# A change to a kernel

A Trainium2 kernel in Tile for eight cores. Each change is traced through the code before it is run; then its result is given, and at the end why.

## The inputs

From the reference program:

~~~python
D_MODEL = 2048
BATCH = 1
SEQ = 512
DEPTH = 1
SGU_WIDTH = D_MODEL
SGU_GROUPS = 8
SGU_GROUP_DIM = SGU_WIDTH // SGU_GROUPS
SGU_CHUNK = 128
GLA_HEADS = 4
GLA_KEY_WIDTH = D_MODEL // 2
GLA_VALUE_WIDTH = D_MODEL
GLA_HEAD_K = GLA_KEY_WIDTH // GLA_HEADS
GLA_HEAD_V = GLA_VALUE_WIDTH // GLA_HEADS
GLA_GATE_RANK = 16
GLA_GATE_TEMP = 16.0
GLA_CHUNK = 64
PEER_HEADS = 8
PEER_N_KEYS = 128
PEER_N_EXPERTS = PEER_N_KEYS * PEER_N_KEYS
PEER_QUERY_DIM = 256
PEER_HALF = PEER_QUERY_DIM // 2
PEER_TOPK = 16
PEER_TOKEN_BLOCK = 64
EPS = 1e-6
IN_SPLIT_SIZES = (SGU_WIDTH, SGU_WIDTH,
                  GLA_KEY_WIDTH, GLA_KEY_WIDTH,
                  GLA_VALUE_WIDTH, GLA_VALUE_WIDTH,
                  GLA_GATE_RANK,
                  D_MODEL, D_MODEL)
IN_WIDTH = sum(IN_SPLIT_SIZES)
kernel_name = "hybrid_sgu_gla_peer_block"
_drawn_inputs = setup_float32
def setup_float32(seed: int = 0) -> dict:
    key = jax.random.key(0)
    ks = jax.random.split(key, 20)
    f32 = jnp.float32
    L, D = DEPTH, D_MODEL
    def nrm(k, shape, scale):
        return jax.random.normal(k, shape, f32) * scale
    return {
        "x": jax.random.normal(ks[0], (BATCH, SEQ, D), f32),
        "g_mix": 1.0 + nrm(ks[1], (L, D), 0.02),
        "w_in": nrm(ks[2], (L, D, IN_WIDTH), D ** -0.5),
        "w_s": nrm(ks[3], (L, SGU_GROUPS, SGU_CHUNK, SGU_CHUNK), SGU_CHUNK ** -0.5),
        "b_s": 1.0 + nrm(ks[4], (L, SGU_GROUPS, SGU_CHUNK), 0.02),
        "ln_v_g": 1.0 + nrm(ks[5], (L, SGU_WIDTH), 0.02),
        "ln_v_b": nrm(ks[6], (L, SGU_WIDTH), 0.02),
        "w_alpha_up": nrm(ks[7], (L, GLA_GATE_RANK, GLA_KEY_WIDTH), GLA_GATE_RANK ** -0.5),
        "b_alpha": nrm(ks[8], (L, GLA_KEY_WIDTH), 0.02),
        "gla_norm_g": 1.0 + nrm(ks[9], (L, GLA_HEAD_V), 0.02),
        "w_branch_a": nrm(ks[10], (L, SGU_WIDTH, D), SGU_WIDTH ** -0.5),
        "w_branch_b": nrm(ks[11], (L, GLA_VALUE_WIDTH, D), GLA_VALUE_WIDTH ** -0.5),
        "w_out": nrm(ks[12], (L, D, D), D ** -0.5),
        "g_ffn": 1.0 + nrm(ks[13], (L, D), 0.02),
        "w_query": nrm(ks[14], (L, D, PEER_HEADS * PEER_QUERY_DIM), D ** -0.5),
        "sub_keys": nrm(ks[15], (L, PEER_HEADS, 2, PEER_N_KEYS, PEER_HALF), PEER_HALF ** -0.5),
        "expert_u": nrm(ks[16], (L, PEER_N_EXPERTS, D), D ** -0.5),
        "expert_v": nrm(ks[17], (L, PEER_N_EXPERTS, D), D ** -0.5),
        "g_final": 1.0 + nrm(ks[18], (D,), 0.02),
    }
def setup_float32(seed=0):
    import zlib
    import numpy as np
    out = dict(_drawn_inputs(seed))
    spreads = {}
    factors = {'g_mix': 3.481,
     'b_s': 8.0,
     'ln_v_g': 8.0,
     'ln_v_b': 8.0,
     'b_alpha': 8.0,
     'gla_norm_g': 8.0,
     'g_ffn': 8.0,
     'w_query': 6.018,
     'sub_keys': 6.024,
     'expert_u': 6.629,
     'expert_v': 5.993,
     'g_final': 2.841}
    for name, (base, spread) in spreads.items():
        noise = np.random.default_rng([zlib.crc32(name.encode()), seed]).standard_normal(out[name].shape)
        drawn = base * np.exp(spread * noise) if base else spread * noise
        out[name] = __import__('jax').numpy.asarray(drawn.astype(out[name].dtype))
    for name, factor in factors.items():
        out[name] = (out[name] * factor).astype(out[name].dtype)
    return out
def setup_inputs():
    return {k: jnp.asarray(v).astype(jnp.bfloat16) for k, v in setup_float32(0).items()}
~~~

## The kernel

This version passes the check below. Parts that the changes do not touch are left out, as marked.

~~~python
import random
from concourse import mybir
import concourse.bass as bass
from concourse.masks import make_identity
F32 = mybir.dt.float32
F16 = mybir.dt.float16
BF = mybir.dt.bfloat16
U32 = mybir.dt.uint32
ACT = mybir.ActivationFunctionType
ALU = mybir.AluOpType
AX = mybir.AxisListType
ALL = ("core_a", "core_b", "hbm")
GROUPS = [list(range(8))]
EPS = 1e-6
def input_shard_spec():
    return {
        "w_s": (None, ALL, None, None),
        "b_s": (None, ALL, None),
        "ln_v_g": (None, ALL),
        "ln_v_b": (None, ALL),
        "w_alpha_up": (None, None, ("core_a", "core_b")),
        "b_alpha": (None, ("core_a", "core_b")),
        "gla_norm_g": (None, "hbm"),
        "w_branch_a": (None, None, ALL),
        "w_branch_b": (None, None, ALL),
        "w_out": (None, None, ALL),
        "g_ffn": (None, ALL),
        "w_query": (None, None, ALL),
        "sub_keys": (None, ALL, None, None, None),
        "expert_u": (None, ALL, None),
        "expert_v": (None, ALL, None),
    }
PLAN = {
    "Ee": (2, 1, 1.5),
    "Ed": (4, 1, 1.5),
    "Ec": (2, 1, 1.5),
    "xt": (16, 0, 0),
    "xgT": (16, 0, 4),
    "junk": (4, 0, 0),
    "wqk": (8, 0, 1),
    "qkl": (2, 0, 1),
    "qkg": (16, 1, 1.4),
    "wal": (0.5, 0, 1),
    "wvav": (16, 0, 1.9),
    "wrau": (16, 1, 3),
    "wg": (16, 1, 4),
    "wab": (16, 2, 5),
    "wow": (8, 4.4, 6),
    "wq": (8, 6, 7),
# ... lines 50 to 145 left out
def _place_in(order):
    off, placed = {}, []
    for n, (kb, a, b) in order:
        size = (int(kb * 1024) + 31) // 32 * 32
        for c in [0] + sorted(o + s for o, s, _, _ in placed):
            if all(c + size <= o or o + s <= c or b < a2 or b2 < a for o, s, a2, b2 in placed):
                off[n] = c
                placed.append((c, size, a, b))
                break
    return off, max(o + s for o, s, _, _ in placed)
def _place(plan):
    rng = random.Random(1)
    best = None
    for trial in range(150):
        w = 0.0 if trial == 0 else 1.0
        order = sorted(plan.items(), key=lambda t: (-t[1][0] * (1 + w * rng.random()), t[1][1]))
        got = _place_in(order)
        if best is None or got[1] < best[1]:
            best = got
    return best
def kernel(tc, ins, outs):
    nc = tc.nc
    off, total = _place(PLAN)
    with (
        tc.sbuf_pool(name="cst", bufs=1) as cp,
        tc.sbuf_pool(name="big", bufs=1) as bp,
        tc.psum_pool(name="mm", bufs=4) as pmm,
        tc.psum_pool(name="tr", bufs=2) as ptr,
        tc.psum_pool(name="ms", bufs=2) as pms,
    ):
        _body(tc, nc, ins, outs[0], off, cp, bp, pmm, ptr, pms)
def _pad(shape, dt):
    n = 512 if dt == F32 else 1024
    for d in shape[2:]:
        n //= d
    return [128, n] + list(shape[2:])
class _InOrder:
    def __init__(self, tc, engine):
        self._tc, self._engine, self._last = tc, engine, None
    def __getattr__(self, name):
        call = getattr(self._engine, name)
        def issue(*args, **kw):
            one = call(*args, **kw)
            if self._last is not None:
                self._tc.add_manual_dep(
                    one.ins, self._last, mybir.DependencyInfo(mybir.DependencyClass.NoSync, mybir.DependencyReason.DATA), reason="issue order"
                )
            self._last = one.ins.name
            return one
        return issue
def _body(tc, nc, ins, out, off, cp, bp, pmm, ptr, pms):
    V, S, T, Y = (_InOrder(tc, e) for e in (nc.vector, nc.scalar, nc.tensor, nc.sync))
    P = nc.gpsimd
    def big(name, shape, dt):
        return bp.tile(list(shape), dt, name=name, offset=off[name])
    def cst(name, shape, dt):
        return cp.tile(list(shape), dt, name=name)
    def mm_ps(shape=(128, 512)):
        return pmm.tile(list(shape), F32, name="mmp", padded_shape=_pad(shape, F32))
    def ms_ps(shape, dt=F32):
        return pms.tile(list(shape), dt, name="msp", padded_shape=_pad(shape, dt))
    def tr_ps(shape, dt):
        return ptr.tile(list(shape), dt, name="trp", padded_shape=_pad(shape, dt))
    def act(out_, in_, func, **kw):
        return S.activation(out=out_, in_=in_, func=func, **kw)
    def tt(eng, out_, a, b, op):
        return eng.tensor_tensor(out=out_, in0=a, in1=b, op=op)
    def stt(out_, a, s, b, op0, op1, **kw):
        return V.scalar_tensor_tensor(out=out_, in0=a, scalar=s, in1=b, op0=op0, op1=op1, **kw)
    def ts(eng, out_, a, s1, op0, s2=None, op1=None):
        if op1 is None:
            return eng.tensor_scalar(out=out_, in0=a, scalar1=s1, scalar2=None, op0=op0)
        return eng.tensor_scalar(out=out_, in0=a, scalar1=s1, scalar2=s2, op0=op0, op1=op1)
    def after(one, prev):
        tc.add_manual_dep(one.ins, prev.ins.name, mybir.DependencyInfo(mybir.DependencyClass.NoSync, mybir.DependencyReason.DATA), reason="issue order")
    def gather(dst, src, pat, sizes=None):
        with tc.collective(replica_groups=GROUPS, shared_outs=[dst], sems=1) as cc:
            (rv,) = cc.sems
            inc = cc.remote_dma_broadcast_einops(dst, src, remote_sem=rv, repeat=pat, sizes=sizes)
            cc.wait_inc(rv, inc, acquire=[dst])
    def alltoall(dst, src, pat, sizes=None):
        with tc.collective(replica_groups=GROUPS, shared_outs=[dst], sems=1) as cc:
            (rv,) = cc.sems
            inc = cc.remote_dma_broadcast_einops(dst, src, remote_sem=rv, rearrange=pat, sizes=sizes)
            cc.wait_inc(rv, inc, acquire=[dst])
    def behind(one, prev):
        tc.add_manual_dep(one.ins, prev.ins.name, mybir.DependencyInfo(mybir.DependencyClass.Sync, mybir.DependencyReason.DATA), reason="load order")
    pid = nc.partition_id()
    xt = big("xt", (128, 4, 2048), BF)
    xsrc = ins["x"][0].rearrange("(a p) d -> p a d", p=128)
    w_in = ins["w_in"][0].rearrange("(a p) n -> p a n", p=128)
    wqk = big("wqk", (128, 16, 256), BF)
    gmr = cst("gmr", (16, 128), BF)
    S.dma_start(out=gmr[:], in_=ins["g_mix"][0].rearrange("(a p) -> a p", p=128))
    wup = cst("wup", (16, 256), BF)
    S.dma_start(out=wup[:], in_=ins["w_alpha_up"][0])
    ba_b = cst("ba_b", (2, 128), BF)
    S.dma_start(out=ba_b[:], in_=ins["b_alpha"][0].rearrange("(a p) -> a p", p=128))
    def load_x(c):
        Y.dma_start(out=xt[:, :, c * 512:(c + 1) * 512], in_=xsrc[:, :, c * 512:(c + 1) * 512])
    def load_qk(c):
        ks = slice(c * 4, c * 4 + 4)
        Y.dma_start(out=wqk[:, ks, 0:128], in_=w_in[:, ks, bass.ds(4096 + pid * 128, 128)])
        Y.dma_start(out=wqk[:, ks, 128:256], in_=w_in[:, ks, bass.ds(5120 + pid * 128, 128)])
    for load, c in ((load_x, 0), (load_qk, 0), (load_x, 1), (load_qk, 1), (load_x, 2), (load_x, 3), (load_qk, 2), (load_qk, 3)):
        load(c)
    wal = big("wal", (128, 16, 16), BF)
    Y.dma_start(out=wal[:], in_=w_in[:, :, 10240:10256])
    wvav = big("wvav", (128, 16, 512), BF)
    for c in range(2):
        ks = slice(c * 8, c * 8 + 8)
        Y.dma_start(out=wvav[:, ks, 0:256], in_=w_in[:, ks, bass.ds(6144 + pid * 256, 256)])
        Y.dma_start(out=wvav[:, ks, 256:512], in_=w_in[:, ks, bass.ds(2048 + pid * 256, 256)])
    gng = cst("gng", (128, 256), BF)
    Y.dma_start(out=gng[:], in_=ins["gla_norm_g"][0:1, :].partition_broadcast(128))
    lng = cst("lng", (128, 256), BF)
    Y.dma_start(out=lng[:], in_=ins["ln_v_g"][0:1, :].partition_broadcast(128))
    lnb = cst("lnb", (128, 256), BF)
    Y.dma_start(out=lnb[:], in_=ins["ln_v_b"][0:1, :].partition_broadcast(128))
    wsr = cst("wsr", (128, 128), BF)
    Y.dma_start(out=wsr[:], in_=ins["w_s"][0, 0])
    bsr = cst("bsr", (1, 128), BF)
    Y.dma_start(out=bsr[:], in_=ins["b_s"][0])
    idb = cst("idb", (128, 128), BF)
    make_identity(nc, idb[:])
    idh = cst("idh", (128, 128), F16)
    V.tensor_copy(idh[:], idb[:])
    idf = cst("idf", (128, 128), F32)
    V.tensor_copy(idf[:], idb[:])
    id2 = cst("id2", (128, 128), BF)
    ts(V, id2[:], idb[:], 2.0, ALU.mult)
    onesf = cst("onesf", (128, 128), F32)
    V.memset(onesf[:], 1.0)
    onesb = cst("onesb", (128, 1), BF)
    V.memset(onesb[:], 1.0)
    onesh = cst("onesh", (128, 128), F16)
    V.memset(onesh[:], 1.0)
    epsc = cst("epsc", (128, 1), F32)
# ... lines 284 to 286 left out
    iota = cst("iota", (128, 128), F16)
    P.iota(iota[:], pattern=[[1, 128]], base=0, channel_multiplier=0, allow_small_or_imprecise_dtypes=True)
    iot16 = cst("iot16", (128, 16), F16)
    P.iota(iot16[:], pattern=[[1, 16]], base=0, channel_multiplier=0, allow_small_or_imprecise_dtypes=True)
    msk = cst("msk", (128, 128), F32)
    P.affine_select(out=msk[:], in_=onesf[:], pattern=[[1, 128]], compare_op=ALU.is_ge, fill=0.0, base=0, channel_multiplier=-1)
    V.memset(msk[0:64, 64:128], 0.0)
    bones = cst("bones", (128, 128), F32)
# ... lines 295 to 299 left out
    V.memset(rmask[:, :, 0:1], 0.0)
    gmp = ms_ps((128, 16), BF)
    T.transpose(gmp[:], gmr[:], idb[0:16, 0:16])
    gmix = cst("gmix", (128, 16), F32)
# ... lines 304 to 306 left out
    def rows_up(c):
        tp = tr_ps((128, 2, 512), BF)
        for j in range(2):
            k = 2 * c + j
            for i in range(4):
                T.transpose(tp[:, j, i * 128:(i + 1) * 128], xt[:, i, k * 128:(k + 1) * 128], idb[:])
        for j in range(2):
            k = 2 * c + j
            ts(V, xgT[:, k], tp[:, j], gmix[:, k:k + 1], ALU.mult)
    def qk_up(c):
        for k in range(2 * c, 2 * c + 2):
            for n in range(2):
                T.matmul(qkp[n][:], lhsT=wqk[:, k, n * 128:(n + 1) * 128], rhs=xgT[:, k], start=(k == 0), stop=(k == 15))
# ... lines 320 to 333 left out
    ssx = cst("ssx", (128, 4), F32)
    V.tensor_reduce(out=ssx[:], in_=ssp4[:], axis=AX.X, op=ALU.add)
    rsx = cst("rsx", (128, 4), F32)
    ts(V, ssx[:], ssx[:], 1.0 / 2048, ALU.mult, EPS, ALU.add)
    tt(P, rsx[:], ssx[:], negh[:], ALU.pow)
    hrsx = cst("hrsx", (128, 4), F32)
    ts(V, hrsx[:], rsx[:], 0.5, ALU.mult)
    rbc = cst("rbc", (128, 512), F32)
    bap = ms_ps((128, 2), BF)
    T.transpose(bap[:], ba_b[:], idb[0:2, 0:2])
    ba = cst("ba", (128, 2), F32)
    V.tensor_copy(ba[:], bap[:])
    qkl = big("qkl", (128, 2, 512), F16)
    qkg = big("qkg", (128, 8, 2, 512), F16)
    alp = ms_ps((16, 64))
    mine = bass.ds(nc.tensor.partition_id() * 64, 64)
    for k in range(16):
        T.matmul(alp[:], lhsT=wal[:, k], rhs=xgT[:, k, mine], start=(k == 0), stop=(k == 15))
    all_ = cst("all_", (16, 64), F32)
    ts(V, qkl[:, 0], qkp[0][:], 1.0 / 64, ALU.mult)
    act(qkl[:, 1], qkp[1][:], ACT.Copy, scale=1.0 / 64)
    V.tensor_copy(all_[:], alp[:])
    alg = cst("alg", (16, 8, 64), F32)
    with tc.collective(replica_groups=GROUPS, shared_outs=[alg[:], qkg[:]], sems=2) as cc:
        inc0 = cc.remote_dma_broadcast_einops(alg[:], all_[:], remote_sem=cc.sems[0], repeat="R p f -> S p R f")
        inc1 = cc.remote_dma_broadcast_einops(qkg[:], qkl[:], remote_sem=cc.sems[1], repeat="R p a f -> S p R a f")
        cc.wait_inc(cc.sems[0], inc0, acquire=[alg[:]])
        cc.wait_inc(cc.sems[1], inc1, acquire=[qkg[:]])
    ps = ms_ps((128, 512))
    for i in range(4):
        dg = cst(f"dga{i}", (128, 128), F32)
        ts(V, dg[:], idf[:], rsx[:, i:i + 1], ALU.mult)
        T.matmul(ps[:, i * 128:(i + 1) * 128], lhsT=onesf[:], rhs=dg[:], start=True, stop=True)
    V.tensor_copy(rbc[:], ps[:])
    alT = cst("alT", (16, 512), F16)
    got1 = tt(V, alT[:], alg[:].rearrange("p r f -> p (r f)"), rbc[0:16], ALU.mult)
    lam = big("lam", (128, 2, 512), F32)
    lamn = big("lamn", (128, 2, 512), F32)
    Bc = big("Bc", (128, 8, 128), F32)
    pvv = []
    def v_tile(i):
        ps = mm_ps()
        for k in range(16):
            T.matmul(ps[:], lhsT=xgT[:, k, i * 128:(i + 1) * 128], rhs=wvav[:, k], start=(k == 0), stop=(k == 15))
            if i == 0 and k in (7, 9):
                log_gate((k - 7) // 2)
        return ps
    def log_gate(d):
        zp = ms_ps((128, 512))
        T.matmul(zp[:], lhsT=wup[:, d * 128:(d + 1) * 128], rhs=alT[:], start=True, stop=True)
        act(lam[:, d], zp[:], ACT.Abs, bias=ba[:, d:d + 1])
        ts(V, lamn[:, d], zp[:], ba[:, d:d + 1], ALU.add, 0.0, ALU.min)
    pvv.append(v_tile(0))
    act(lam[:], lam[:], ACT.Exp, scale=-1.0)
    act(lam[:], lam[:], ACT.Ln, bias=1.0)
    pv = nc.vector.partition_id()
    pair = bass.ds((pv // 2) * 2, 2)
    qf = big("qf", (128, 8, 128), F16)
    kf = big("kf", (128, 8, 128), F16)
    rb2 = rbc[:].unsqueeze(1).to_broadcast([128, 2, 512])
    for d in range(2):
        tt(V, lamn[:, d], lamn[:, d], lam[:, d], ALU.subtract)
        V.tensor_tensor_scan(out=Bc[:, 4 * d:4 * d + 4].rearrange("p a b -> p (a b)"),
                             data0=rmask[:].rearrange("p a b -> p (a b)"), data1=lamn[:, d],
                             initial=0.0, op0=ALU.mult, op1=ALU.add)
    SC = 1.0 / 16
    Ea = big("Ea", (128, 8, 128), F32)
# ... lines 401 to 414 left out
    act(Eb[:, :, 64:128], Ee[:], ACT.Exp, scale=-SC)
    stt(qf[:].rearrange("p (d i) t -> p d (i t)", d=2), qkg[:, pair, 0], 4.0, rb2, ALU.mult, ALU.mult)
    stt(kf[:].rearrange("p (d i) t -> p d (i t)", d=2), qkg[:, pair, 1], 64.0, rb2, ALU.mult, ALU.mult)
    tt(P, Ec[:], Bc[:, :, 63:64].to_broadcast([128, 8, 64]), Bc[:, :, 0:64], ALU.subtract)
    tt(P, Ed[:], Bc[:, :, 127:128].to_broadcast([128, 8, 128]), Bc[:], ALU.subtract)
    act(Ee[:], Ee[:], ACT.Exp, scale=SC)
    act(Ec[:], Ec[:], ACT.Exp, scale=SC)
    act(Ed[:], Ed[:], ACT.Exp, scale=SC)
    tt(V, kinv[:], kf[:], Eb[:], ALU.mult)
    tt(V, qd64[:, :, 0:64], qf[:, :, 0:64], Ea[:, :, 0:64], ALU.mult)
    V.tensor_copy(dec[:], Ea[:, :, 127:128])
    tt(V, qd64[:, :, 64:128], qf[:, :, 64:128], Ee[:], ALU.mult)
    tt(V, ke128[:], kf[:], Ed[:], ALU.mult)
    tt(P, ke64[:], kf[:, :, 0:64], Ec[:], ALU.mult)
    wrau = big("wrau", (128, 16, 512), BF)
    behind(Y.dma_start(out=wrau[:, :, 0:256], in_=w_in[:, :, bass.ds(8192 + pid * 256, 256)]), got1)
    behind(Y.dma_start(out=wrau[:, :, 256:512], in_=w_in[:, :, bass.ds(pid * 256, 256)]), got1)
    wg = big("wg", (128, 16, 512), BF)
    behind(Y.dma_start(out=wg[:, :, 0:256], in_=w_in[:, :, bass.ds(10256 + pid * 256, 256)]), got1)
    behind(Y.dma_start(out=wg[:, :, 256:512], in_=w_in[:, :, bass.ds(12304 + pid * 256, 256)]), got1)
    vv = big("v", (128, 4, 256), F16)
    gv = big("gv", (128, 4, 256), F32)
    bst = cst("bst", (128, 4, 6), F32)
    mv = cst("mv", (128, 4, 2), F32)
    for i in range(4):
        ps = pvv[0] if i == 0 else v_tile(i)
        act(vv[:, i], ps[:, 0:256], ACT.Copy, scale=rsx[:, i:i + 1])
        act(gv[:, i], ps[:, 256:512], ACT.Gelu, scale=rsx[:, i:i + 1])
        if i == 1:
            act(q64h[:], qd64[:, :, 64:128], ACT.Copy)
        V.bn_stats(out=bst[:, i], in_=gv[:, i])
        V.bn_aggr(out=mv[:, i], in_=bst[:, i])
    bsp = ms_ps((128, 2), BF)
    T.transpose(bsp[:, 0:1], bsr[:], idb[0:1, 0:1])
    bs = cst("bs", (128, 1), F32)
    V.tensor_copy(bs[:], bsp[:, 0:1])
    wsp = ms_ps((128, 128), BF)
    T.transpose(wsp[:], wsr[:], idb[:])
    wsc = cst("wsc", (128, 128), BF)
    V.tensor_copy(wsc[:], wsp[:])
# ... lines 455 to 457 left out
    us = [None] * 16
    usrc = ins["expert_u"][0]
    def stage_u(j0, j1, prev=None):
        for j in range(j0, j1):
            us[j] = big(f"us{j}", (128, 2048), BF)
            ld = Y.dma_start(out=us[j][:], in_=usrc[j * 128:(j + 1) * 128, :])
            if prev is not None:
                behind(ld, prev)
    def turn_u(j0, j1):
        for e in range(j0, j1):
# ... lines 468 to 470 left out
            for hf in range(2):
                if hf == 0:
                    tp = pmm.tile([128, 8, 128], BF, name="mmp", padded_shape=_pad((128, 8, 128), BF))
                else:
                    tp = tr_ps((128, 8, 128), BF)
                for d in range(8):
                    dd = hf * 8 + d
                    T.transpose(tp[:, d], us[e][:, dd * 128:(dd + 1) * 128], idb[:])
                dst = ut[q][:, hf * 8:hf * 8 + 8, j * 128:(j + 1) * 128]
                if hf == 0:
                    act(dst, tp[:], ACT.Copy)
                else:
                    V.tensor_copy(dst, tp[:])
    lst = cst("lst", (128, 4, 2), F32)
# ... lines 485 to 496 left out
    vln = big("vln", (128, 4, 256), F16)
    def norm_a():
        got = V.tensor_reduce(out=lsr[:].rearrange("p a b -> p (a b)"), in_=lsg[:].rearrange("p r f -> p f r"), axis=AX.X, op=ALU.add)
        behind(Y.dma_start(out=wab[:, 0], in_=ins["w_branch_a"][0].rearrange("(a p) n -> p a n", p=128)), got)
        behind(Y.dma_start(out=wab[:, 1], in_=ins["w_branch_b"][0].rearrange("(a p) n -> p a n", p=128)), got)
        stage_u(0, 6, got)
        ts(V, lsr[:], lsr[:], 0.125, ALU.mult)
        V.tensor_copy(lmu[:], lsr[:, :, 0])
        tt(V, lvr[:], lmu[:], lmu[:], ALU.mult)
        tt(V, lvr[:], lsr[:, :, 1], lvr[:], ALU.subtract)
        ts(V, lvr[:], lvr[:], EPS, ALU.add)
        tt(P, lrs[:], lvr[:], negh[:], ALU.pow)
    def norm_b():
        stt(lms[:], lmu[:], -1.0, lrs[:], ALU.mult, ALU.mult)
        for i in range(4):
            act(vl[:, i], gv[:, i], ACT.Identity, scale=lrs[:, i:i + 1], bias=lms[:, i:i + 1])
    def norm_c(i):
        tt(V, vl[:, i:i + 2], vl[:, i:i + 2], lng[:].unsqueeze(1).to_broadcast([128, 2, 256]), ALU.mult)
        tt(V, vln[:, i:i + 2], vl[:, i:i + 2], lnb[:].unsqueeze(1).to_broadcast([128, 2, 256]), ALU.add)
    keT = big("keT", (128, 4, 256), F16)
    of = big("of", (128, 4, 256), F32)
# ... lines 518 to 522 left out
    def gla_keys(i):
        tp = tr_ps((128, 256), F16)
        for d in range(2):
            T.transpose(tp[:, d * 128:(d + 1) * 128], ke128[:, 4 * d + i], idh[:])
        act(keT[:, i], tp[:], ACT.Copy)
    def gla_att(i):
        ap_ = ms_ps((128, 256))
        for d in range(2):
            T.matmul(ap_[:, 0:128], lhsT=kinv[:, 4 * d + i], rhs=qd64[:, 4 * d + i], start=(d == 0), stop=(d == 1))
        for d in range(2):
            T.matmul(ap_[0:64, 128:192], lhsT=ke64[:, 4 * d + i], rhs=q64h[:, 4 * d + i], start=(d == 0), stop=(d == 1))
        tt(V, attm[:, i], ap_[:, 0:128], msk[:], ALU.mult)
        V.tensor_copy(attm[0:64, i, 64:128], ap_[0:64, 128:192])
    def gla_state(i):
        sp_ = ms_ps((128, 512))
        for d in range(2):
            T.matmul(sp_[:, d * 256:(d + 1) * 256], lhsT=keT[:, i, d * 128:(d + 1) * 128], rhs=vv[:, i], start=True, stop=True)
        for d in range(2):
            if i == 0:
                V.tensor_copy(St[:, d], sp_[:, d * 256:(d + 1) * 256])
            else:
                stt(St[:, d], St[:, d], dec[:, 4 * d + i], sp_[:, d * 256:(d + 1) * 256], ALU.mult, ALU.add)
        V.tensor_copy(Sh[:, i % 2], St[:])
    def gla_out(i):
        op_ = ms_ps((128, 256))
        T.matmul(op_[:], lhsT=attm[:, i], rhs=vv[:, i], start=True, stop=(i == 0))
        if i > 0:
            for d in range(2):
                T.matmul(op_[:], lhsT=q128[:, 4 * d + i], rhs=Sh[:, (i - 1) % 2, d], start=False, stop=(d == 1))
        act(of[:, i], op_[:], ACT.Copy)
        act(jnk2[:], op_[:], ACT.Square, accum_out=oss[:, i:i + 1])
    tt(V, q128[:], qf[:], Ea[:], ALU.mult)
    steps = [(gla_keys, 0), (gla_keys, 1), (gla_keys, 2), (gla_att, 0), (gla_state, 0), (gla_att, 1), (gla_out, 0), (gla_att, 2),
             (gla_state, 1), (gla_out, 1), (gla_att, 3), (gla_state, 2), (gla_out, 2), (gla_out, 3)]
    def out_stats():
        osr = cst("osr", (128, 4), F32)
        osp = osg[:, pair, :]
        V.tensor_copy(osr[:].unsqueeze(1), osp[:, 0:1])
        tt(V, osr[:].unsqueeze(1), osr[:].unsqueeze(1), osp[:, 1:2], ALU.add)
        ts(V, osr[:], osr[:], 1.0 / 512, ALU.mult, EPS, ALU.add)
        ors = cst("ors", (128, 4), F32)
        tt(P, ors[:], osr[:], negh[:], ALU.pow)
        tt(V, ors[:], ors[:], hrsx[:], ALU.mult)
        return ors
    gu = big("gu", (128, 4, 256), F32)
    sr = big("sr", (128, 4, 256), F32)
    sgu = big("sgu", (128, 4, 256), F16)
    sgT = big("sguT", (128, 2, 512), F16)
    og = big("og", (128, 4, 256), F16)
    ogT = big("ogT", (128, 2, 512), F16)
    def spatial(i):
        ps = ms_ps((128, 256))
        T.matmul(ps[:], lhsT=wsT[:], rhs=vln[:, i], start=True, stop=True)
        stt(sgu[:, i], ps[:], bs[:, 0:1], gu[:, i], ALU.add, ALU.mult)
    def turn(src, dst):
        for c in range(2):
            tp = tr_ps((128, 512), F16)
            for i in range(4):
                T.transpose(tp[:, i * 128:(i + 1) * 128], src[:, i, c * 128:(c + 1) * 128], idh[:])
            V.tensor_copy(dst[:, c], tp[:])
    between = {(1, 3): norm_a, (1, 11): norm_b, (2, 3): lambda: norm_c(0), (2, 11): lambda: norm_c(2),
               (3, 0): lambda: spatial(0), (3, 6): lambda: spatial(1), (3, 12): lambda: spatial(2)}
    for i in range(4):
        ps = mm_ps()
        for k in range(16):
            T.matmul(ps[:], lhsT=xgT[:, k, i * 128:(i + 1) * 128], rhs=wrau[:, k], start=(k == 0), stop=(k == 15))
            if (i, k) in between:
                between[i, k]()
            if k % 4 == 1 and steps and i * 16 + k > 0:
                do, j = steps.pop(0)
                do(j)
                if (do, j) == (gla_out, 3):
                    osg = cst("osg", (128, 8, 4), F32)
                    gather(osg[:], oss[:], "R p f -> S p R f")
        act(gu[:, i], ps[:, 256:512], ACT.Gelu, scale=rsx[:, i:i + 1])
        act(sr[:, i], ps[:, 0:256], ACT.Tanh, scale=hrsx[:, i:i + 1])
        stt(sr[:, i], sr[:, i], 1.0, ps[:, 0:256], ALU.add, ALU.mult)
        tt(V, sr[:, i], sr[:, i], gng[:], ALU.mult)
    sgTg = big("sgTg", (128, 8, 2, 512), F16)
    xown = big("xown", (128, 4, 256), BF)
    Y.dma_start(out=xown[:], in_=xsrc[:, :, bass.ds(pid * 256, 256)])
    th = big("th", (128, 4, 512), F16)
    oTg = big("oTg", (128, 8, 2, 512), F16)
    for n in range(4):
        ps = mm_ps()
        for k in range(16):
            T.matmul(ps[:], lhsT=wg[:, k, n * 128:(n + 1) * 128], rhs=xgT[:, k], start=(k == 0), stop=(k == 15))
            if (n, k) == (0, 3):
                spatial(3)
            if (n, k) == (0, 9):
                turn(sgu, sgT)
                gather(sgTg[:], sgT[:], "R p a f -> S p R a f")
                ors = out_stats()
                for i in range(4):
                    stt(og[:, i], of[:, i], ors[:, i:i + 1], sr[:, i], ALU.mult, ALU.mult)
            if (n, k) == (1, 5):
                turn(og, ogT)
                gather(oTg[:], ogT[:], "R p a f -> S p R a f")
        gsc = big("gsc" if n % 2 == 0 else "gsc2", (128, 512), F32)
        tt(V, gsc[:], ps[:], rbc[:], ALU.mult)
        act(th[:, n], gsc[:], ACT.Tanh, scale=0.5)
    m_loc = big("mloc", (128, 2, 512), F16)
    mT = big("mT", (128, 2, 8, 512), F16)
    m1 = big("m1", (128, 2, 512), F32)
    wow = big("wow", (128, 16, 256), BF)
    for n in range(2):
        ps = mm_ps()
        for k in range(16):
            one = T.matmul(ps[:], lhsT=wab[:, 0, k, n * 128:(n + 1) * 128], rhs=sgTg[:, k // 2, k % 2], start=(k == 0), stop=(k == 15))
            if n == 0 and k == 0:
                stage_u(6, 12, one)
                behind(Y.dma_start(out=wow[:], in_=ins["w_out"][0].rearrange("(a p) n -> p a n", p=128)), one)
        stt(m1[:, n], th[:, n], 1.0, ps[:], ALU.add, ALU.mult)
    turn_u(0, 3)
    for n in range(2):
        ps = mm_ps()
        for k in range(16):
            one = T.matmul(ps[:], lhsT=wab[:, 1, k, n * 128:(n + 1) * 128], rhs=oTg[:, k // 2, k % 2], start=(k == 0), stop=(k == 15))
            if n == 0 and k == 0:
                stage_u(12, 16, one)
        m2 = big("m2", (128, 512), F32)
        stt(m2[:], th[:, 2 + n], 1.0, ps[:], ALU.add, ALU.mult)
        tt(V, m_loc[:, n], m1[:, n], m2[:], ALU.add)
        gather(mT[:, n], m_loc[:, n], "R p f -> S p R f")
    turn_u(3, 9)
    g2r = cst("g2r", (2, 128), BF)
    Y.dma_start(out=g2r[:], in_=ins["g_ffn"][0].rearrange("(a p) -> a p", p=128))
    g2p = ms_ps((128, 2), BF)
    T.transpose(g2p[:], g2r[:], idb[0:2, 0:2])
    g2h = cst("g2h", (128, 2), F32)
    ts(V, g2h[:], g2p[:], 0.5, ALU.mult)
    x2f = big("x2f", (128, 2, 512), F32)
    x2g = big("x2g", (128, 2, 512), F16)
# ... lines 656 to 659 left out
    for n in range(2):
        for i in range(4):
            T.matmul(xps[n][:, i * 128:(i + 1) * 128], lhsT=xown[:, i, n * 128:(n + 1) * 128], rhs=id2[:], start=(i == 0), stop=False,
                     skip_group_check=True)
    for a in range(2):
        for n in range(2):
            for r in range(8):
                one = T.matmul(xps[n][:], lhsT=wow[:, 2 * r + a, n * 128:(n + 1) * 128], rhs=mT[:, a, r], start=False, stop=(a == 1 and r == 7),
                         skip_group_check=True)
            if (a, n) == (0, 0):
                behind(Y.dma_start(out=wq[:], in_=ins["w_query"][0].rearrange("(a p) n -> p a n", p=128)), one)
    for n in range(2):
        ts(V, x2g[:, n], xps[n][:], g2h[:, n:n + 1], ALU.mult)
# ... lines 673 to 692 left out
    Y.dma_start(out=skr[:], in_=ins["sub_keys"][0, 0].rearrange("a k d -> k a d"))
# ... lines 694 to 703 left out
    for a in range(2):
        for n in range(2):
# ... lines 706 to 710 left out
            if (a, n) == (1, 0):
                rbp = ms_ps((128, 512))
                for i in range(4):
                    dg = cst(f"dgh{i}", (128, 128), F16)
                    ts(V, dg[:], idf[:], rs2[:, i:i + 1], ALU.mult)
                    T.matmul(rbp[:, i * 128:(i + 1) * 128], lhsT=onesh[:], rhs=dg[:], start=True, stop=True)
                rbh = cst("rbh", (128, 512), F16)
                V.tensor_copy(rbh[:], rbp[:])
# ... lines 719 to 721 left out
    actg = big("actg", (128, 16, 512), F16)
    def act_u(e, between=None):
        ps = mm_ps()
        for k in range(16):
            T.matmul(ps[:], lhsT=ut[e // 4][:, k, (e % 4) * 128:(e % 4 + 1) * 128], rhs=h2T[:, k % 2, k // 2],
                     start=(k == 0), stop=(k == 15))
            if between is not None and k == 3:
                between()
        act(actg[:, e], ps[:], ACT.Gelu)
    def scores():
        pss = [ms_ps((128, 512)) for _ in range(2)]
        for i in range(4):
            for n in range(2):
                c = (i % 2) * 256 + n * 128
                T.matmul(pss[i // 2][:, c:c + 128], lhsT=qT[:, n, i * 128:(i + 1) * 128], rhs=skT[:, n], start=True, stop=True)
        for i in range(4):
            act(sc[:, i].rearrange("p a b -> p (a b)"), pss[i // 2][:, (i % 2) * 256:(i % 2) * 256 + 256], ACT.Copy, scale=rs64[:, i:i + 1])
        turn_u(15, 16)
    act_u(0, scores)
    sc2 = big("sc2", (128, 4, 2, 128), F32)
    tv = cst("tv", (128, 4, 2, 16), F32)
# ... lines 743 to 748 left out
    NEG = -3.0e38
    def best16(chains):
        for v, p, r, w in chains:
            V.max(v[:, 0:8], r)
        for v, p, r, w in chains:
            V.max_index(p[:, 0:8], v[:, 0:8], r)
        for v, p, r, w in chains:
            V.match_replace(w, v[:, 0:8], r, NEG)
        for v, p, r, w in chains:
            V.max(v[:, 8:16], w)
        for v, p, r, w in chains:
            V.max_index(p[:, 8:16], v[:, 8:16], w)
    for i in range(0, 4, 2):
        best16([(tv[:, j, n], ti[:, j, n], sc[:, j, n], sc2[:, j, n]) for j in (i, i + 1) for n in range(2)])
        for j in (i, i + 1):
            tt(V, cand[:, j].rearrange("p (a b) -> p a b", b=16),
               tv[:, j, 0].unsqueeze(2).to_broadcast([128, 16, 16]), tv[:, j, 1].unsqueeze(1).to_broadcast([128, 16, 16]), ALU.add)
        best16([(bv[:, j], bi[:, j], cand[:, j], cand2[:, j]) for j in (i, i + 1)])
    V.tensor_copy(tf[:], ti[:])
    lists = cst("lists", (128, 3, 4, 16), F32)
    pu = cst("pu", (128, 2, 4, 16), U32)
    pf = cst("pf", (128, 2, 4, 16), F16)
    ts(V, pu[:, 0], bi[:], 4, ALU.logical_shift_right)
    ts(V, pu[:, 1], bi[:], 15, ALU.bitwise_and)
    V.tensor_copy(pf[:], pu[:])
    for n in range(2):
        eq = big("eq", (128, 4, 16, 16), F16)
        tt(V, eq[:].rearrange("p a b c -> p (a b) c"),
           pf[:, n].rearrange("p a b -> p (a b)").unsqueeze(2).to_broadcast([128, 64, 16]),
           iot16[:].unsqueeze(1).to_broadcast([128, 64, 16]), ALU.is_equal)
        for i in range(4):
            tt(V, eq[:, i], eq[:, i], tf[:, i, n].unsqueeze(1).to_broadcast([128, 16, 16]), ALU.mult)
        V.tensor_reduce(out=lists[:, n].rearrange("p a b -> p (a b)"), in_=eq[:].rearrange("p a b c -> p (a b) c"), axis=AX.X, op=ALU.add)
    lsT = big("lsT", (16, 3, 512), F32)
    Ls = big("Ls", (128, 3, 64), F32)
    Gs = big("Gs", (128, 4, 8, 16, 16), F16)
    G = big("G", (128, 4, 8, 16, 16), F16)
    vs = []
    vsrc = ins["expert_v"][0].rearrange("(a p) d -> p a d", p=128)
    def load_v(q, prev=None):
        v = big(f"V{q}", (128, 4, 2048), BF)
        ld = Y.dma_start(out=v[:], in_=vsrc[:, 4 * q:4 * q + 4])
        if prev is not None:
            behind(ld, prev)
        vs.append(v)
    def rows_out(i0):
        for i in range(i0, i0 + 2):
            tp = tr_ps((128, 256), F32)
            for n in range(2):
                T.transpose(tp[:, n * 128:(n + 1) * 128], x2f[:, n, i * 128:(i + 1) * 128], idf[:])
            act(x2t[:, i], tp[:], ACT.Copy)
    def send_rows():
        x2r = big("x2r", (128, 4, 256), F32)
        alltoall(x2r[:], x2t[:], "R (S t) i c -> S (R t) i c")
        return x2r
    def softmax():
        bs_ = cst("bsub", (128, 4, 16), F32)
        tt(V, bs_[:], bv[:], bv[:, :, 0:1].to_broadcast([128, 4, 16]), ALU.subtract)
        act(bs_[:], bs_[:], ACT.Exp)
        bz = cst("bz", (128, 4), F32)
        V.tensor_reduce(out=bz[:], in_=bs_[:], axis=AX.X, op=ALU.add)
        V.reciprocal(bz[:], bz[:])
        tt(V, lists[:, 2], bs_[:], bz[:].unsqueeze(2).to_broadcast([128, 4, 16]), ALU.mult)
    def send_lists():
        for n in range(3):
            lp = ms_ps((16, 512)) if n < 2 else tr_ps((16, 512), F32)
            for i in range(4):
                T.transpose(lp[:, i * 128:(i + 1) * 128], lists[:, n, i], idf[:])
            V.tensor_copy(lsT[:, n].rearrange("k (s i u) -> k s i u", s=8, i=4), lp[:].rearrange("k (i s u) -> k s i u", i=4, s=8))
        alltoall(Ls[:], lsT[:], "R k c (S t) -> S (R k) c t")
    def weigh(g):
        ab = big(f"AB{g % 4}", (128, 2, 4, 128), F16)
        gp = ms_ps((128, 4, 128))
        for j in range(4):
            t = g * 4 + j
            ts(P if j == 0 else V, ab[:, 0, j], iota[:], Ls[:, 0, t:t + 1], ALU.is_equal, Ls[:, 2, t:t + 1], ALU.mult)
            seen.append(ts(V, ab[:, 1, j], iota[:], Ls[:, 1, t:t + 1], ALU.is_equal))
            T.matmul(gp[:, j], lhsT=ab[:, 1, j], rhs=ab[:, 0, j], start=True, stop=True)
        i, t0 = g // 4, (g % 4) * 4
        act(Gs[:, i, :, :, t0:t0 + 4].rearrange("p s i t -> p t (s i)"), gp[:], ACT.Copy)
        if g % 4 == 3:
            alltoall(G[:, i].rearrange("p r i t -> p r (i t)"), Gs[:, i].rearrange("p s i t -> p s (i t)"), "R p S x -> S p R x")
    def gate(i):
        for e in range(0, 16, 4):
            for f in range(e, e + 4):
                a3 = actg[:, f, i * 128:(i + 1) * 128].rearrange("p (r u) -> p r u", u=16)
                tt(V, a3, a3, G[:, i, :, f], ALU.mult)
    seen = []
    groups = {7: (0, 2), 8: (2, 4), 9: (4, 6), 10: (6, 8), 11: (8, 10), 12: (10, 12), 13: (12, 14), 14: (14, 16)}
    for e in range(16):
        if e > 0:
            act_u(e)
        if e == 0:
            load_v(0, got2)
        if e == 1:
            x2t = big("x2t", (128, 4, 256), F32)
            rows_out(0)
        if e == 2:
            rows_out(2)
            x2r = send_rows()
        if e == 4:
            softmax()
        if e == 5:
            send_lists()
        for g in range(*groups.get(e, (0, 0))):
            weigh(g)
        if e in (7, 8, 11):
            load_v({7: 1, 8: 2, 11: 3}[e], seen[0])
    gf8 = cst("gf8", (128, 256), BF)
    for n in range(8):
        Y.dma_start(out=gf8[n * 16:(n + 1) * 16, :], in_=ins["g_final"][n * 256:(n + 1) * 256].unsqueeze(0).broadcast_to((16, 256)))
    pick = cst("pick", (128, 240), F16)
    V.memset(pick[:], 0.0)
    V.tensor_copy(pick[:, 112:128], bones[:, 0:16])
    rds = [None] * 4
    def total(i):
        rd = rds[i]
        if i < 3:
            fa = big(f"fa{i % 2}", (128, 256), F32)
            V.tensor_reduce(out=fa[:], in_=rd[:].rearrange("p r c -> p c r"), axis=AX.X, op=ALU.add)
            tt(V, fa[:], fa[:], x2r[:, i], ALU.add)
        else:
            fa = last
            add_last(6, 8)
# ... lines 873 to 876 left out
    def add_last(n0, n1):
        for n in range(n0, n1):
            T.matmul(last[:], lhsT=pick[:, (7 - n) * 16:(7 - n) * 16 + 128], rhs=rds[3][:, n], start=False, stop=(n == 7))
    def finish(i, fa, fss):
        fsp = ms_ps((128, 1))
        T.matmul(fsp[:], lhsT=bones[:], rhs=fss[:], start=True, stop=True)
        frs = cst(f"frs{i}", (128, 1), F32)
        act(frs[:], fsp[:], ACT.Sqrt, scale=1.0 / 2048, bias=epsc[:])
        V.reciprocal(frs[:], frs[:])
        fo = big(f"fo{i % 2}", (128, 256), BF)
        stt(fo[:], fa[:], frs[:], gf8[:], ALU.mult, ALU.mult)
        fg = big(f"fg{i % 2}", (128, 2048), BF)
        gather(fg[:], fo[:], "R (n t) c -> S (R t) (n c)", sizes=dict(n=8))
        Y.dma_start(out=out[0, i * 128:(i + 1) * 128, :], in_=fg[:])
    gate(0)
    for i in range(4):
        pt = big(f"pt{i % 2}", (128, 2048), F16)
        rds[i] = big(f"rd{i % 2}", (128, 8, 256), F16)
        for n in range(4):
            ps = mm_ps()
            for e in range(16):
                T.matmul(ps[:], lhsT=actg[:, e, i * 128:(i + 1) * 128], rhs=vs[e // 4][:, e % 4, n * 512:(n + 1) * 512],
                   start=(e == 0), stop=(e == 15))
            if i == 3 and n == 3:
                act(pt[:, 1536:1792], ps[:, 0:256], ACT.Copy)
                V.tensor_copy(pt[:, 1792:2048], ps[:, 256:512])
            elif n % 2 == 0:
                act(pt[:, n * 512:(n + 1) * 512], ps[:], ACT.Copy)
            else:
                V.tensor_copy(pt[:, n * 512:(n + 1) * 512], ps[:])
            if i < 3 and n == 3:
                alltoall(rds[i][:], pt[:], "R (S t) (n c) -> S (n t) R c", sizes=dict(n=8))
            if i < 3 and n == 0:
# ... lines 910 to 923 left out
~~~

## The check

Each version is built for the chip and then run in the instruction-level simulator with its race detector on. The run must end, and the outputs must be finite and agree with the reference within bounds. A version can fail by a data race, a semaphore race, a deadlock, NaN or inf, wrong values, a read of memory that it has not written, or a refusal by the build. The simulator fills memory that was never written with NaN and refuses most reads of bytes that still belong to an earlier tile. Tile gives a tile its slot at its first write; tiles of one tag take their slots in the order in which the code first writes them, while other ready work may be reordered; a deadlock over slots is found when the kernel is built.

## Change 1, to the kernel above

~~~diff
--- before.py
+++ after.py
@@ -31,6 +31,7 @@
         "expert_v": (None, ALL, None),
     }
 PLAN = {
+    "Lh": (0.375, 7.5, 7.6),
     "Ee": (2, 1, 1.5),
     "Ed": (4, 1, 1.5),
     "Ec": (2, 1, 1.5),
@@ -256,16 +257,6 @@
         ks = slice(c * 8, c * 8 + 8)
         Y.dma_start(out=wvav[:, ks, 0:256], in_=w_in[:, ks, bass.ds(6144 + pid * 256, 256)])
         Y.dma_start(out=wvav[:, ks, 256:512], in_=w_in[:, ks, bass.ds(2048 + pid * 256, 256)])
-    gng = cst("gng", (128, 256), BF)
-    Y.dma_start(out=gng[:], in_=ins["gla_norm_g"][0:1, :].partition_broadcast(128))
-    lng = cst("lng", (128, 256), BF)
-    Y.dma_start(out=lng[:], in_=ins["ln_v_g"][0:1, :].partition_broadcast(128))
-    lnb = cst("lnb", (128, 256), BF)
-    Y.dma_start(out=lnb[:], in_=ins["ln_v_b"][0:1, :].partition_broadcast(128))
-    wsr = cst("wsr", (128, 128), BF)
-    Y.dma_start(out=wsr[:], in_=ins["w_s"][0, 0])
-    bsr = cst("bsr", (1, 128), BF)
-    Y.dma_start(out=bsr[:], in_=ins["b_s"][0])
     idb = cst("idb", (128, 128), BF)
     make_identity(nc, idb[:])
     idh = cst("idh", (128, 128), F16)
@@ -359,24 +350,28 @@
         inc1 = cc.remote_dma_broadcast_einops(qkg[:], qkl[:], remote_sem=cc.sems[1], repeat="R p a f -> S p R a f")
         cc.wait_inc(cc.sems[0], inc0, acquire=[alg[:]])
         cc.wait_inc(cc.sems[1], inc1, acquire=[qkg[:]])
-    ps = ms_ps((128, 512))
-    for i in range(4):
-        dg = cst(f"dga{i}", (128, 128), F32)
-        ts(V, dg[:], idf[:], rsx[:, i:i + 1], ALU.mult)
-        T.matmul(ps[:, i * 128:(i + 1) * 128], lhsT=onesf[:], rhs=dg[:], start=True, stop=True)
-    V.tensor_copy(rbc[:], ps[:])
-    alT = cst("alT", (16, 512), F16)
-    got1 = tt(V, alT[:], alg[:].rearrange("p r f -> p (r f)"), rbc[0:16], ALU.mult)
     lam = big("lam", (128, 2, 512), F32)
     lamn = big("lamn", (128, 2, 512), F32)
     Bc = big("Bc", (128, 8, 128), F32)
     pvv = []
+    got = []
+    alT = cst("alT", (16, 512), F16)
+    def row_scales():
+        ps = ms_ps((128, 512))
+        for i in range(4):
+            dg = cst(f"dga{i}", (128, 128), F32)
+            ts(V, dg[:], idf[:], rsx[:, i:i + 1], ALU.mult)
+            T.matmul(ps[:, i * 128:(i + 1) * 128], lhsT=onesf[:], rhs=dg[:], start=True, stop=True)
+        V.tensor_copy(rbc[:], ps[:])
+        got.append(tt(V, alT[:], alg[:].rearrange("p r f -> p (r f)"), rbc[0:16], ALU.mult))
     def v_tile(i):
         ps = mm_ps()
         for k in range(16):
             T.matmul(ps[:], lhsT=xgT[:, k, i * 128:(i + 1) * 128], rhs=wvav[:, k], start=(k == 0), stop=(k == 15))
-            if i == 0 and k in (7, 9):
-                log_gate((k - 7) // 2)
+            if i == 0 and k == 2:
+                row_scales()
+            if i == 0 and k in (10, 12):
+                log_gate((k - 10) // 2)
         return ps
     def log_gate(d):
         zp = ms_ps((128, 512))
@@ -427,11 +422,21 @@
     tt(V, ke128[:], kf[:], Ed[:], ALU.mult)
     tt(P, ke64[:], kf[:, :, 0:64], Ec[:], ALU.mult)
     wrau = big("wrau", (128, 16, 512), BF)
-    behind(Y.dma_start(out=wrau[:, :, 0:256], in_=w_in[:, :, bass.ds(8192 + pid * 256, 256)]), got1)
-    behind(Y.dma_start(out=wrau[:, :, 256:512], in_=w_in[:, :, bass.ds(pid * 256, 256)]), got1)
+    behind(Y.dma_start(out=wrau[:, :, 0:256], in_=w_in[:, :, bass.ds(8192 + pid * 256, 256)]), got[0])
+    behind(Y.dma_start(out=wrau[:, :, 256:512], in_=w_in[:, :, bass.ds(pid * 256, 256)]), got[0])
+    gng = cst("gng", (128, 256), BF)
+    Y.dma_start(out=gng[:], in_=ins["gla_norm_g"][0:1, :].partition_broadcast(128))
+    lng = cst("lng", (128, 256), BF)
+    Y.dma_start(out=lng[:], in_=ins["ln_v_g"][0:1, :].partition_broadcast(128))
+    lnb = cst("lnb", (128, 256), BF)
+    Y.dma_start(out=lnb[:], in_=ins["ln_v_b"][0:1, :].partition_broadcast(128))
+    wsr = cst("wsr", (128, 128), BF)
+    Y.dma_start(out=wsr[:], in_=ins["w_s"][0, 0])
+    bsr = cst("bsr", (1, 128), BF)
+    Y.dma_start(out=bsr[:], in_=ins["b_s"][0])
     wg = big("wg", (128, 16, 512), BF)
-    behind(Y.dma_start(out=wg[:, :, 0:256], in_=w_in[:, :, bass.ds(10256 + pid * 256, 256)]), got1)
-    behind(Y.dma_start(out=wg[:, :, 256:512], in_=w_in[:, :, bass.ds(12304 + pid * 256, 256)]), got1)
+    behind(Y.dma_start(out=wg[:, :, 0:256], in_=w_in[:, :, bass.ds(10256 + pid * 256, 256)]), got[0])
+    behind(Y.dma_start(out=wg[:, :, 256:512], in_=w_in[:, :, bass.ds(12304 + pid * 256, 256)]), got[0])
     vv = big("v", (128, 4, 256), F16)
     gv = big("gv", (128, 4, 256), F32)
     bst = cst("bst", (128, 4, 6), F32)
@@ -580,7 +585,7 @@
             for i in range(4):
                 T.transpose(tp[:, i * 128:(i + 1) * 128], src[:, i, c * 128:(c + 1) * 128], idh[:])
             V.tensor_copy(dst[:, c], tp[:])
-    between = {(1, 3): norm_a, (1, 11): norm_b, (2, 3): lambda: norm_c(0), (2, 11): lambda: norm_c(2),
+    between = {(1, 3): norm_a, (1, 11): norm_b, (2, 3): lambda: norm_c(0), (3, 2): lambda: norm_c(2),
                (3, 0): lambda: spatial(0), (3, 6): lambda: spatial(1), (3, 12): lambda: spatial(2)}
     for i in range(4):
         ps = mm_ps()
@@ -615,7 +620,7 @@
                 ors = out_stats()
                 for i in range(4):
                     stt(og[:, i], of[:, i], ors[:, i:i + 1], sr[:, i], ALU.mult, ALU.mult)
-            if (n, k) == (1, 5):
+            if (n, k) == (1, 9):
                 turn(og, ogT)
                 gather(oTg[:], ogT[:], "R p a f -> S p R a f")
         gsc = big("gsc" if n % 2 == 0 else "gsc2", (128, 512), F32)
@@ -765,7 +770,7 @@
                tv[:, j, 0].unsqueeze(2).to_broadcast([128, 16, 16]), tv[:, j, 1].unsqueeze(1).to_broadcast([128, 16, 16]), ALU.add)
         best16([(bv[:, j], bi[:, j], cand[:, j], cand2[:, j]) for j in (i, i + 1)])
     V.tensor_copy(tf[:], ti[:])
-    lists = cst("lists", (128, 3, 4, 16), F32)
+    lists = cst("lists", (128, 3, 4, 16), F16)
     pu = cst("pu", (128, 2, 4, 16), U32)
     pf = cst("pf", (128, 2, 4, 16), F16)
     ts(V, pu[:, 0], bi[:], 4, ALU.logical_shift_right)
@@ -779,7 +784,8 @@
         for i in range(4):
             tt(V, eq[:, i], eq[:, i], tf[:, i, n].unsqueeze(1).to_broadcast([128, 16, 16]), ALU.mult)
         V.tensor_reduce(out=lists[:, n].rearrange("p a b -> p (a b)"), in_=eq[:].rearrange("p a b c -> p (a b) c"), axis=AX.X, op=ALU.add)
-    lsT = big("lsT", (16, 3, 512), F32)
+    lsT = big("lsT", (16, 3, 512), F16)
+    Lh = big("Lh", (128, 3, 64), F16)
     Ls = big("Ls", (128, 3, 64), F32)
     Gs = big("Gs", (128, 4, 8, 16, 16), F16)
     G = big("G", (128, 4, 8, 16, 16), F16)
@@ -811,11 +817,12 @@
         tt(V, lists[:, 2], bs_[:], bz[:].unsqueeze(2).to_broadcast([128, 4, 16]), ALU.mult)
     def send_lists():
         for n in range(3):
-            lp = ms_ps((16, 512)) if n < 2 else tr_ps((16, 512), F32)
+            lp = ms_ps((16, 512), F16) if n < 2 else tr_ps((16, 512), F16)
             for i in range(4):
-                T.transpose(lp[:, i * 128:(i + 1) * 128], lists[:, n, i], idf[:])
+                T.transpose(lp[:, i * 128:(i + 1) * 128], lists[:, n, i], idh[:])
             V.tensor_copy(lsT[:, n].rearrange("k (s i u) -> k s i u", s=8, i=4), lp[:].rearrange("k (i s u) -> k s i u", i=4, s=8))
-        alltoall(Ls[:], lsT[:], "R k c (S t) -> S (R k) c t")
+        alltoall(Lh[:], lsT[:], "R k c (S t) -> S (R k) c t")
+        V.tensor_copy(Ls[:], Lh[:])
     def weigh(g):
         ab = big(f"AB{g % 4}", (128, 2, 4, 128), F16)
         gp = ms_ps((128, 4, 128))
@@ -837,7 +844,7 @@
     groups = {7: (0, 2), 8: (2, 4), 9: (4, 6), 10: (6, 8), 11: (8, 10), 12: (10, 12), 13: (12, 14), 14: (14, 16)}
     for e in range(16):
         if e > 0:
-            act_u(e)
+            act_u(e, send_lists if e == 6 else None)
         if e == 0:
             load_v(0, got2)
         if e == 1:
@@ -846,10 +853,8 @@
         if e == 2:
             rows_out(2)
             x2r = send_rows()
-        if e == 4:
+        if e == 5:
             softmax()
-        if e == 5:
-            send_lists()
         for g in range(*groups.get(e, (0, 0))):
             weigh(g)
         if e in (7, 8, 11):
~~~

### Trace

1. The diff, hunk by hunk.
   - PLAN gains `"Lh": (0.375, 7.5, 7.6)`, a third-stage buffer of 384 bytes.
   - The loads of `gng`, `lng`, `lnb`, `wsr` and `bsr` leave their place before `idb`.
   - The `rbc`/`alT` block becomes `row_scales()`, called at `k == 2` of `v_tile(0)`. `log_gate` moves from k 7, 9 to 10, 12. `got1` becomes `got[0]`.
   - The five loads reappear on Y between `wrau` and `wg`.
   - `norm_c(2)` moves from (2, 11) to (3, 2).
   - `turn(og, ogT)` and its gather move from (1, 5) to (1, 9).
   - `lists` and `lsT` go from F32 to F16. `Lh` F16 is new, and `Ls` stays F32.
   - `send_lists` transposes F16 through `idh`, exchanges into `Lh`, then copies to `Ls`.
   - `softmax` moves to e == 5, and `send_lists` into `act_u(6)` at k == 3.

2. Size of `Lh`: 3 * 64 * 2 = 384 bytes, and int(0.375 * 1024) = 384, a multiple of 32, so the entry fits exactly. `lsT` now needs 3 * 512 * 2 = 3072 bytes where F32 needed 6144, so its old entry is large enough. The entries of `Ls` and of most stage-7 buffers are in lines 50 to 145, left out. The growth is small, so no sum is formed.

3. Are the five moved loads still ahead of their readers? The printed readers are `T.transpose(bsp[:, 0:1], bsr[:], ...)`, `T.transpose(wsp[:], wsr[:], idb[:])`, `norm_c` for `lng` and `lnb`, and the `gng` product after each `wrau` tile. All stand later in the code than the new place, and each DMA writes the whole tile under the same name.

4. Can the new place close a cycle? Y now stalls on `got[0]` before these loads. `got[0]` is a V instruction needing `alg`, `rsx` and the `row_scales` matmuls. Those matmuls stand on T behind `v_tile(0)` k = 0, 1, 2, which need `wvav[:, 0:8]`. The `wvav` loads stand on Y before `wrau`. T reaches the `bsr` transpose only after all v tiles, and no v tile needs `bsr`. The chain runs one way.

5. `row_scales` by hand. k = 0, 1, 2 accumulate into an `mmp` bank. Four dg products and four matmuls then write columns 0:128 to 384:512 of an `msp` bank. k = 3 resumes the `mmp` group. Does `start=True` in the middle clear that group's bits? The Trainium skill's page on PSUM says that a first matmul clears only its own 2 KiB bank; the tiles are padded to a bank each, so the group is untouched. The four starts within the `msp` bank use disjoint columns and each is complete in itself, so cleared bits lose nothing.

6. Order of `alT` and `rbc`. `alT` is written at k == 2 and read by `log_gate(0)` at k == 10 and `log_gate(1)` at 12; (10 - 10) // 2 = 0 and (12 - 10) // 2 = 1, so both halves of `lam` are filled before the Exp. `rbc` is written before `rb2` is formed and used. The `msp` tag order remains `alp`, row tile, zp, zp. `got` inside `norm_a` is a local name and does not disturb the list.

7. `norm_c(2)` at (3, 2) writes `vln[:, 2:4]`. `spatial(0)` at (3, 0) and `spatial(1)` at (3, 6) read entries 0 and 1, written by `norm_c(0)` at (2, 3). `spatial(2)` at (3, 12) and `spatial(3)` in the next loop read entries 2 and 3. Writers precede readers.

8. `turn(og, ogT)` at (1, 9) follows the `og` writes at (0, 9). `oTg` is first read in the second `wab` loop. Closed by those lines.

9. The list exchange. The first transpose has input `lists[:, n, i]`, [128, 16] F16, identity `idh` F16 and output [16, 128] F16. The Trainium skill's page on PSUM says a 2-byte transpose writes pairs into aligned words. Here each run is 128 elements at a start of i * 256 bytes, contiguous and even, so every element lands in place. The tile is 1024 bytes in a 2 KiB bank. V may read F16 from PSUM.

10. Is `Ls` complete before `weigh`? `alltoall` waits with `acquire=[dst]` on `Lh`, `V.tensor_copy(Ls[:], Lh[:])` reads all 3 * 64 values, and both V and P read `Ls` as F32 pointer scalars from e == 7. `softmax` at e == 5 fills `lists[:, 2]` before `send_lists` inside `act_u(6)`. The V copy waits for the peers, whose sends need only V work that stands before their own copies, so no wait closes on itself. The F16 transposes take two `msp` slots and one `trp` slot, and `weigh` asks for `msp` only later.

11. Values. The first two lists hold integers below 128, exact in F16. The third holds softmax weights, rounded by about 2^-11 relative, and `ab` was F16 already. Wrong values are not a threat here.

12. Which instructions write `lists` at its new dtype? Two kinds. `tt(V, lists[:, 2], ..., ALU.mult)` is an elementwise product. The other is `V.tensor_reduce(out=lists[:, n]..., in_=eq..., axis=AX.X, op=ALU.add)`, with n = 0 and 1: a sum of 16 terms whose output is now F16. Before the change this add wrote F32.

13. Does the build take an add-reduction into F16? The Trainium skill does not say. Numerically it is harmless, as only one of the 16 terms is nonzero. A build check on low-precision accumulation, which the task's list of refusals names, looks at the dtype and the op, not at the data. The other add-reductions with printed output dtypes, `ssx`, `bz` and `fa`, all write F32; `lsr` is declared in left-out lines. `kernel` opens only pools, with no printed scope permitting low precision, and the call carries no flag such as the one `P.iota` gets for its small dtype. The reduce is reached when the kernel is built, on every schedule.

14. Weighing. The moved loads, the moved row scales, the later `norm_c` and `turn`, and the F16 exchange all close on printed lines. The one item left open is the F16 output of the add `tensor_reduce` into `lists`. If it is refused, that comes first, before any simulation. If it is accepted, the riskiest new access is the read of `Lh`, closed by the acquire in `alltoall`. The forecast is a refusal by the build over this low-precision sum, held with moderate confidence because the rule itself is not printed.

Verdict before the run: the build refuses it (chance of passing: 34 in 100).

### Result

The version was refused by the build.

~~~text
ValueError: Not accumulating in float32! This might be a precision bug. Fix or silence `with nc.allow_low_precision(reason=...):`
~~~

## Trying a fix

Steps 12 to 14 found this fault: the message's "Not accumulating in float32!" is the add `tensor_reduce` into `lists`, F16 since this change. The sum needs an F32 destination, then a copy into `lists`, keeping the exchange F16. The printed sums `ssx`, `bz` and `fa` are F32.

~~~diff
--- before.py
+++ after.py
@@ -777,4 +777,5 @@
     ts(V, pu[:, 1], bi[:], 15, ALU.bitwise_and)
     V.tensor_copy(pf[:], pu[:])
+    lsf = cst("lsf", (128, 64), F32)
     for n in range(2):
         eq = big("eq", (128, 4, 16, 16), F16)
@@ -784,5 +785,6 @@
         for i in range(4):
             tt(V, eq[:, i], eq[:, i], tf[:, i, n].unsqueeze(1).to_broadcast([128, 16, 16]), ALU.mult)
-        V.tensor_reduce(out=lists[:, n].rearrange("p a b -> p (a b)"), in_=eq[:].rearrange("p a b c -> p (a b) c"), axis=AX.X, op=ALU.add)
+        V.tensor_reduce(out=lsf[:], in_=eq[:].rearrange("p a b c -> p (a b) c"), axis=AX.X, op=ALU.add)
+        V.tensor_copy(lists[:, n].rearrange("p a b -> p (a b)"), lsf[:])
     lsT = big("lsT", (16, 3, 512), F16)
     Lh = big("Lh", (128, 3, 64), F16)
~~~

The add now writes F32, and the copy rounds nothing, since both lists hold integers below 128. The new tile takes 256 bytes per partition, less than the 384 that `lists` gave up. Its reuse for n = 1 is ordered on V. The refusal may have hidden a later fault: the placement of `Lh` against buffers in left-out PLAN lines, or the moved exchange. A pass is more likely than not. Chance of passing: 72 in 100.

The patched version passed the check.

The run confirms that the build takes the sum once it writes F32, and that the version with `Lh` and the moved loads passes together; no hunk was tested alone, and the patched version was not run on a chip. The patch cures the fault and keeps the F16 exchange and every moved line. It gives up 256 bytes per partition and adds two copies on V. The message also offers a `with nc.allow_low_precision(reason=...)` block around the reduce, which would need neither the tile nor the copies.

## Why change 1 failed

The builder refuses an add-reduction whose output is not float32 unless `nc.allow_low_precision` encloses it. That rule comes from the message, which names no line; the run bears out that the reduce into `lists` was meant, since redirecting that one call let the build through. Before the change the `F32` declaration of `lists` satisfied the rule. The values would lose nothing either way, because at most one term of each sum is nonzero.

On a chip. The build refuses this version, so no program exists and nothing reaches a chip.

The trace in hindsight. The forecast was right, and by the true cause. Steps 12 and 13 decided it. Step 1 is false in a detail: it calls `Lh` a third-stage buffer, though its PLAN entry runs from 7.5 to 7.6. So is step 10, which says that the peers' sends "need only V work": the V copies into `lsT` first need the `T.transpose` calls on `lists`, and the softmax list also needs the Exp on S. That work also stands before the copy in the code, so the conclusion holds. Step 10 also says that `alltoall` waits: its `cc.wait_inc` executes nothing by itself, and it is the later copy out of `Lh`, named in `acquire`, that waits for the count. Step 13 says that a list of refusals names this check, but the check as printed speaks only of a refusal by the build, so the rule was partly a guess. The result settled its doubt: the build tests dtype and op, not data. Step 2 rested on left-out PLAN lines and formed no sum, so step 14 goes too far where it says that the F16 exchange closes on printed lines. The refusal tested neither it nor the schedule steps; the pass of the patched version, which keeps those lines, supports their conclusions.

To carry over. When a change narrows a tile's dtype, look up every instruction that writes the tile, and for an add-reduction check that its output is still float32 or that a low-precision scope encloses the call, even where the sum is exact.
